# A change to a kernel

A Trainium2 kernel in raw Bass. Each change is traced through the code before it is run; then its result is given, and at the end why.

## The inputs

From the reference program:

~~~python
D_MODEL = 1024
BATCH = 1
SEQ = 256
DEPTH = 1
EPS = 1e-6
ROPE_THETA = 10000.0
Q_BLOCK = 128
A_HEADS = 8
A_HEAD_DIM = 64
A_WIDTH = A_HEADS * A_HEAD_DIM
MOBA_BLOCK = 256
MOBA_TOPK = 3
B_HEADS = 8
B_NOPE = 64
B_ROPE = 32
B_QK = B_NOPE + B_ROPE
B_V = 64
B_Q_RANK = 384
B_KV_RANK = 256
B_WIDTH = B_HEADS * B_V
D_FF = 4 * D_MODEL
IN_SPLITS = (A_WIDTH, A_WIDTH, A_WIDTH, B_Q_RANK, B_KV_RANK, B_ROPE, D_MODEL, D_MODEL)
IN_WIDTH = sum(IN_SPLITS)
kernel_name = "hybrid_gated_moba_mla_block"
_drawn_inputs = setup_inputs
def setup_inputs(seed: int = 0) -> dict:
    key = jax.random.key(seed)
    ks = jax.random.split(key, 15)
    def dense(k, fan_in, shape):
        return jax.random.normal(k, shape, jnp.float32) * fan_in ** -0.5
    def gain(k, shape):
        return 1.0 + 0.02 * jax.random.normal(k, shape, jnp.float32)
    return {
        "x": jax.random.normal(ks[0], (BATCH, SEQ, D_MODEL), jnp.float32),
        "g_mix": gain(ks[1], (DEPTH, D_MODEL)),
        "w_in": dense(ks[2], D_MODEL, (DEPTH, D_MODEL, IN_WIDTH)),
        "b_gate": 0.02 * jax.random.normal(ks[3], (DEPTH, 2, D_MODEL), jnp.float32),
        "g_cq": gain(ks[4], (DEPTH, B_Q_RANK)),
        "w_q_up": dense(ks[5], B_Q_RANK, (DEPTH, B_Q_RANK, B_HEADS * B_QK)),
        "g_ckv": gain(ks[6], (DEPTH, B_KV_RANK)),
        "w_kv_up": dense(ks[7], B_KV_RANK, (DEPTH, B_KV_RANK, B_HEADS * (B_NOPE + B_V))),
        "w_o_a": dense(ks[8], A_WIDTH, (DEPTH, A_WIDTH, D_MODEL)),
        "w_o_b": dense(ks[9], B_WIDTH, (DEPTH, B_WIDTH, D_MODEL)),
        "w_out": dense(ks[10], D_MODEL, (DEPTH, D_MODEL, D_MODEL)),
        "g_mlp": gain(ks[11], (DEPTH, D_MODEL)),
        "w_ff1": dense(ks[12], D_MODEL, (DEPTH, D_MODEL, D_FF)),
        "w_ff2": dense(ks[13], D_FF, (DEPTH, D_FF, D_MODEL)),
        "g_final": gain(ks[14], (D_MODEL,)),
    }
def setup_inputs(seed=0):
    import zlib
    import numpy as np
    out = dict(_drawn_inputs(seed))
    spreads = {}
    factors = {'g_mix': 8.0, 'b_gate': 8.0, 'g_cq': 8.0, 'g_ckv': 8.0, 'g_mlp': 9.054, 'g_final': 8.278}
    for name, (base, spread) in spreads.items():
        noise = np.random.default_rng([zlib.crc32(name.encode()), seed]).standard_normal(out[name].shape)
        drawn = base * np.exp(spread * noise) if base else spread * noise
        out[name] = jnp.asarray(drawn.astype(out[name].dtype))
    for name, factor in factors.items():
        out[name] = (out[name] * factor).astype(out[name].dtype)
    return out
~~~

## The kernel

This version passes the check below. Parts that the changes do not touch are left out, as marked.

~~~python
from contextlib import ExitStack
import numpy as np
import concourse.bass as bass
from concourse import mybir
F32 = mybir.dt.float32
F32R = mybir.dt.float32r
BF16 = mybir.dt.bfloat16
ALU = mybir.AluOpType
ACT = mybir.ActivationFunctionType
AX_X = mybir.AxisListType.X
P = 128
SEQ, D = 256, 1024
TT = SEQ // P
KT = D // P
A_HEADS, A_DIM = 8, 64
A_WIDTH = A_HEADS * A_DIM
B_HEADS, B_NOPE, B_ROPE, B_V = 8, 64, 32, 64
B_QK = B_NOPE + B_ROPE
Q_RANK, KV_RANK = 384, 256
D_FF = 4 * D
EPS = 1e-6
ROPE_THETA = 10000.0
SCALE_A = float(A_DIM) ** -0.5
SCALE_B = float(B_QK) ** -0.5
MASKED = -3.0e38
HALF = 512
COL_QA, COL_KA, COL_VA = 0, A_WIDTH, 2 * A_WIDTH
COL_CQ = 3 * A_WIDTH
COL_CKV = COL_CQ + Q_RANK
CKV_W = KV_RANK + B_ROPE
COL_GATE = COL_CKV + CKV_W
CQ, CKV, KA, QA, VA, QB0, QB1, KVB0, KVB1, GATE0 = range(10)
NGATE = 2 * D // HALF
CHUNKS = GATE0 + NGATE
SHAPE = {CQ: (Q_RANK, KT), CKV: (CKV_W, KT), KA: (HALF, KT), QA: (HALF, KT), VA: (HALF, KT),
         QB0: (4 * B_QK, 3), QB1: (4 * B_QK, 3), KVB0: (HALF, 2), KVB1: (HALF, 2)}
SHAPE.update({GATE0 + n: (HALF, KT) for n in range(NGATE)})
SLOTS = 4
SLOT_W = 2048
UNITS_OF = {}
# ... lines 41 to 45 left out
U_GATE = UNITS_OF[GATE0][0]
U_WO = _u
U_OUT = U_WO + 4
U_FF = U_OUT + 4
FF_CHUNKS = D_FF // HALF
UNITS = U_FF + 4 * FF_CHUNKS
AHEAD = SLOTS - 1
HEAD_ORDER = (0, 2, 4, 6, 1, 3, 5, 7)
GROUPS = [(path, t, HEAD_ORDER[h:h + (4 >> t)]) for path in range(2) for t in range(TT)
          for h in range(0, 8, 4 >> t)]
NG = len(GROUPS)
G_SLOT = 1
STEPS = 4 * NGATE
O_GROUP = [max(g for g in range(NG) if GROUPS[g][:2] == (path, t)) for path in range(2) for t in range(TT)]
O_STEP = [g + G_SLOT + 3 for g in O_GROUP]
QK_BANK = (7, 4, 5, 6)
Y_BANK = (2, 0, 2, 0)
WARM_UP = 36
ROW_BANK = (2, 3, 0, 1)
def rope_tables(dim):
    half = dim // 2
    inv = np.power(np.float32(ROPE_THETA), -np.arange(half, dtype=np.float32) / np.float32(half))
    ang = np.arange(SEQ, dtype=np.float32)[:, None] * inv.astype(np.float32)[None, :]
    cos, sin = np.cos(ang).astype(np.float32), np.sin(ang).astype(np.float32)
    c = np.concatenate([cos, cos], axis=1).reshape(TT, P, dim).transpose(1, 0, 2)
    s = np.concatenate([-sin, sin], axis=1).reshape(TT, P, dim).transpose(1, 0, 2)
    return np.ascontiguousarray(np.stack([c, s], axis=1))
def hybrid_block(nc, x, g_mix, w_in, b_gate, g_cq, w_q_up, g_ckv, w_kv_up, w_o_a, w_o_b, w_out,
# ... lines 74 to 82 left out
    with ExitStack() as ctx:
        def sb(name, shape, dt):
            return ctx.enter_context(nc.sbuf_tensor(name, shape, dt))
        def sem(name):
            return ctx.enter_context(nc.semaphore(name))
# ... lines 88 to 100 left out
        rows = sb("rows", [P, 4, HALF], F32)
        prob = sb("prob", [P, 4, HALF], F32)
# ... lines 103 to 107 left out
        ident_h = sb("ident_h", [P, P], BF16)
        causal = sb("causal", [P, P], BF16)
# ... lines 110 to 114 left out
        negmax = sb("negmax", [P, NG, 4], F32)
        rowsum = sb("rowsum", [P, 4, 8], F32)
        rrow = sb("rrow", [P, 4, 8], F32)
        ps = ctx.enter_context(nc.psum_tensor("ps", [P, 8, HALF], F32))
        N_MIX, N_CQ, N_CKV, N_MLP, N_FIN = 0, 2, 4, 6, 8
        R_QA, R_QB = 10, 12
        SSQ_MLP, SSQ_FIN = 6, 10
# ... lines 122 to 160 left out
        qkT_ready = sem("qkT_ready")
        scored = sem("scored")
        max_ready = sem("max_ready")
        p_ready = sem("p_ready")
        p_turned = sem("p_turned")
        pT_ready = sem("pT_ready")
        pv_done = sem("pv_done")
        rrow_ready = sem("rrow_ready")
        o_rows = sem("o_rows")
        o_turned = sem("o_turned")
        oT_hi_done = sem("oT_hi_done")
        oT_lo_done = sem("oT_lo_done")
        gate_lin = sem("gate_lin")
        gate_done = sem("gate_done")
        y_done = sem("y_done")
        m_part = sem("m_part")
# ... lines 177 to 198 left out
        ACT_READ = {CQ: (lat_rows, 2), CKV: (lat_rows, 4), VA: (act_read, 2), QB0: (rows_act, 2),
                    QB1: (rows_act, 4), KVB0: (rows_act, 6), KVB1: (rows_act, 8)}
        DVE_READ = {CKV: (krope_done, 2), KA: (rows_dve, 2), QA: (rows_dve, 4), QB0: (rows_dve, 6),
                    QB1: (rows_dve, 8)}
        DVE_READ.update({GATE0 + q: (gate_lin, TT * (q + 1)) for q in range(NGATE)})
        def used(u):
            for c in range(CHUNKS):
                first, n, _ = UNITS_OF[c]
                if first <= u < first + n:
                    if u < first + n - 1:
                        return chunk_half, 1 + sum(UNITS_OF[b][1] == 2 for b in range(c))
                    return chunk_done, TT * (c + 1)
            if u < U_OUT:
                return y_done, 4 + u - U_WO + 1
            if u < U_FF:
                return mix_done, 3 + (u - U_OUT) // 2
            return (u_done, 2) if u < U_FF + 2 else (w2_used, u - U_FF - 1)
        def bcast(ap, n):
            return ap.unsqueeze(1).broadcast_to([P, n, ap.shape[-1]])
        def unit_source(u):
# ... lines 219 to 234 left out
        def unit_width(u):
            if u >= U_FF:
                return SLOT_W
            s = unit_source(u).shape
            return s[1] * s[2]
# ... lines 240 to 242 left out
            def load_unit(u):
                s, src = u % SLOTS, unit_source(u)
                dst = raw[:, s, 0:unit_width(u)].rearrange("p (k n) -> p k n", k=src.shape[1])
                if u >= SLOTS:
                    sp.wait_ge(wlo_ready, 2 * (u - SLOTS) + 2)
                if u == 0:
                    half = src.shape[1] // 2
                    sp.dma_start(dst[:, 0:half, :], src[:, 0:half, :]).then_inc(first_landed, 16)
                    dst, src = dst[:, half:, :], src[:, half:, :]
                sp.dma_start(dst, src).then_inc(raw_landed[s], 16)
            def load_ff(c, j):
                s = (U_FF + j) % SLOTS
                sp.wait_ge(wlo_ready, (c * 8) + 2 * (U_FF + j - SLOTS) + 2)
                if j < 2:
                    src = w1_v[:, :, bass.ds(c * HALF + j * 256, 256)]
                    dst = raw[:, s, :].rearrange("p (k n) -> p k n", k=KT)
                else:
                    src = w_ff2[0, bass.ds(c * HALF + (j - 2) * 256, 256), :].rearrange(
                        "(f p) n -> p f n", p=P)
                    dst = raw[:, s, :].rearrange("p (k n) -> p k n", k=2)
                sp.dma_start(dst, src).then_inc(raw_landed[s], 16)
# ... lines 264 to 278 left out
        def _(pool):
            pool.memset(ident[:, :], 0.0).then_inc(zeroed, 1)
            pool.memset(ident_h[:, :], 0.0).then_inc(zeroed, 1)
            pool.memset(causal[:, :], 0.0).then_inc(zeroed, 1)
            pool.memset(neg_half[:, :], -0.5).then_inc(zeroed, 1)
            pool.wait_ge(zeroed, 4)
            for m in (ident, ident_h):
                pool.affine_select(out=m[:, :], in_=m[:, :], compare_op=ALU.not_equal, fill=1.0, base=0,
# ... lines 287 to 289 left out
            with nc.allow_non_contiguous_dma(reason="columns of gains, a few KB"):
                pool.dma_start(gcol[:, KT:KT + 3], g_cq[0].rearrange("(k p) -> p k", p=P)).then_inc(gcol_landed, 16)
                pool.dma_start(gcol[:, KT + 3:KT + 5], g_ckv[0].rearrange("(k p) -> p k", p=P)).then_inc(gcol_landed, 16)
            pool.dma_start(tab_a[:, :, :, :], rope_a).then_inc(tab_landed, 16)
            pool.dma_start(tab_b[:, :, :, :], rope_b).then_inc(tab_landed, 16)
            n_var = [0]
            n_rstd = [0]
            def inverse_root(src, dst, w, width, rest=EPS):
                pool.tensor_scalar(var[:, dst:dst + w], src, 1.0 / width, rest, ALU.mult,
                                   ALU.add).then_inc(var_done, 1)
                n_var[0] += 1
                pool.wait_ge(var_done, n_var[0])
                pool.tensor_tensor(rstd[:, dst:dst + w], var[:, dst:dst + w], neg_half[:, 0:w],
                                   ALU.pow).then_inc(rstd_done, 1)
                n_rstd[0] += 1
                pool.wait_ge(rstd_done, n_rstd[0])
            def scaled(src, dst, factor):
                pool.tensor_scalar(rstd[:, dst:dst + TT], rstd[:, src:src + TT], factor, None,
                                   ALU.mult).then_inc(rstd_done, 1)
                n_rstd[0] += 1
            pool.wait_ge(ssq_done, 2)
            inverse_root(ssq[:, N_MIX:N_MIX + TT], N_MIX, TT, D)
            scaled(N_MIX, R_QA, SCALE_A)
            pool.wait_ge(ssq_done, 4)
            inverse_root(ssq[:, N_CQ:N_CQ + TT], N_CQ, TT, Q_RANK)
            scaled(N_CQ, R_QB, SCALE_B)
            pool.wait_ge(ssq_done, 6)
            inverse_root(ssq[:, N_CKV:N_CKV + TT], N_CKV, TT, KV_RANK)
            pool.wait_ge(latT, 3)
            b_row = b_gate[0].rearrange("a d -> (a d)")
            for t in range(TT):
                pool.dma_start(gates[:, t, :], b_row.partition_broadcast(P)).then_inc(bias_landed, 16)
            pool.wait_ge(scored, NG)
            pool.dma_start(g_mlp_row, g_mlp[0].partition_broadcast(P)).then_inc(grow_landed, 16)
            pool.dma_start(g_fin_row, g_final.partition_broadcast(P)).then_inc(grow_landed, 16)
            for base, src, dst in ((6, SSQ_MLP, N_MLP), (10, SSQ_FIN, N_FIN)):
                for t in range(TT):
                    first = ssq[:, src + 2 * t:src + 2 * t + 1]
                    pool.wait_ge(ssq_done, base + 2 * t + 1)
                    pool.tensor_scalar(var[:, 10:11], first, 1.0 / D, EPS, ALU.mult, ALU.add).then_inc(var_done, 1)
                    n_var[0] += 1
                    pool.wait_ge(var_done, n_var[0])
                    pool.wait_ge(ssq_done, base + 2 * t + 2)
                    inverse_root(ssq[:, src + 2 * t + 1:src + 2 * t + 2], dst + t, 1, D, var[:, 10:11])
        RSTD_MIX, RSTD_QA, RSTD_CQ, RSTD_QB, RSTD_CKV, RSTD_MLP, RSTD_FIN = 1, 2, 3, 4, 5, 6, 8
        @block.scalar
        def _(act):
            def copy(dst, src, scale=1.0):
                return nc.scalar.activation(dst, src, ACT.Copy, scale=scale)
            def high(u, h):
                s, w = u % SLOTS, unit_width(u) // 2
                if u == 0:
                    act.wait_ge((first_landed, raw_landed[0])[h], 16)
                elif h == 0:
                    act.wait_ge(raw_landed[s], 16 * (u // SLOTS + 1))
                    if u >= SLOTS:
                        act.wait_ge(*used(u - SLOTS))
                copy(whi[:, s, h * w:(h + 1) * w], raw[:, s, h * w:(h + 1) * w]).then_inc(whi_ready, 1)
            def high_unit(u):
                high(u, 0)
                high(u, 1)
            def squares(src, n, col, junk):
                nc.scalar.activation(junk, src, ACT.Square, accum_out=ssq[:, col:col + 1]).then_inc(ssq_done, 1)
            def chunk(c, t):
                act.wait_ge(chunk_done, TT * c + t + 1)
                return ps[:, 2 * (c % 2) + t, 0:SHAPE[c][0]]
            def qkT_copy(e):
                act.wait_ge(qk_turned, e + 1)
                bank = QK_BANK[e % 4]
                src = ps[:, bank, :].rearrange("p (b s) -> p b s", b=4)
                if e < 4:
                    which, t = 1 - e // 2, e % 2
                    copy(qkT_a[:, which, :, t * P:(t + 1) * P], src).then_inc(qkT_ready, 1)
                else:
                    which, c, t = (e - 4) // 4, (e - 4) % 4 // 2, e % 2
                    copy(qkT_b[0:B_QK, which, 4 * c:4 * c + 4, t * P:(t + 1) * P],
                         src[0:B_QK, :, :]).then_inc(qkT_ready, 1)
            def up_rows(c, t):
                src = chunk(c, t).rearrange("p (h n) -> p h n", h=4)
# ... lines 369 to 382 left out
            def up_both(c):
                up_rows(c, 0)
                up_rows(c, 1)
# ... lines 386 to 448 left out
            def exps(g):
                path, t, heads = GROUPS[g]
                keys = P * (t + 1)
                act.wait_ge(max_ready, g + 1)
                if g >= 2:
                    act.wait_ge(p_turned, g - 1)
                for i, h in enumerate(heads):
                    e = nc.scalar.activation(prob[:, g % 2, i * keys:(i + 1) * keys],
                                             ps[:, 4 + g % 2, i * keys:(i + 1) * keys], ACT.Exp,
                                             bias=negmax[:, g, i:i + 1],
                                             accum_out=rowsum[:, 2 * path + t, h:h + 1])
                e.then_inc(p_ready, 1)
            def tanh_rows(q):
                for t in range(TT):
                    act.wait_ge(gate_lin, TT * q + t + 1)
                    nc.scalar.activation(gates[:, t, q * HALF:(q + 1) * HALF],
                                         gates[:, t, q * HALF:(q + 1) * HALF], ACT.Tanh,
                                         scale=0.5).then_inc(gate_done, 1)
            def oT_high(j):
                path, t = divmod(j, 2)
                act.wait_ge(o_turned, j + 1)
                copy(oT_hi[:, path, :, t * P:(t + 1) * P],
                     ps[:, 6, :].rearrange("p (b s) -> p b s", b=4)).then_inc(oT_hi_done, 1)
            for s in range(STEPS):
                if s == 0:
                    up_both(KVB1)
                if s < 2:
                    qkT_copy(8 + 2 * s)
                    qkT_copy(9 + 2 * s)
# ... lines 478 to 485 left out
            def turned_high(j, done, ready, t, half, scale=1.0):
                act.wait_ge(done, j + 1)
                copy(xT_hi[:, 4 * half:4 * half + 4, t * P:(t + 1) * P],
                     ps[:, 4 + j, :].rearrange("p (b s) -> p b s", b=4), scale).then_inc(ready, 1)
# ... lines 490 to 497 left out
            turned_high(3, m_turned, mT_hi, 1, 1, 0.5)
            def res_squares(i, done, col):
                act.wait_ge(done, i + 1)
                t, n = divmod(i, 2)
                squares(xs[:, t, n * HALF:(n + 1) * HALF], HALF, col + i, prob[:, i, :])
# ... lines 503 to 515 left out
            def high_ff(c, j, h):
                s = (U_FF + j) % SLOTS
                if h == 0:
                    act.wait_ge(raw_landed[s], c * 16 + 16 * ((U_FF + j) // SLOTS + 1))
                    if j == 3:
                        act.wait_ge(w2_used, c * 2)
                    elif j < 6:
                        act.wait_ge(u_done, c * 2 + j - 3)
                    else:
                        act.wait_ge(w2_used, c * 2 + 1)
                w = SLOT_W // 2
                copy(whi[:, s, h * w:(h + 1) * w], raw[:, s, h * w:(h + 1) * w]).then_inc(whi_ready, 1)
            def relu(c, p):
                act.wait_ge(u_done, c * 2 + p + 1)
                nc.scalar.activation(prob[:, p, :], ps[:, 4 + p, :], ACT.Relu).then_inc(u_relu, 1)
            def u_high(c, p):
                act.wait_ge(u_sq, c * 2 + p + 1)
                copy(lat_hi[:, 2 * p:2 * p + 2, :].rearrange("p a b -> p (a b)"), prob[:, 2 + p, :])\
                    .then_inc(uT_hi_done, 1)
            def mlp_chunk(c, last=False):
                high_ff(c, 3, 0)
                high_ff(c, 3, 1)
# ... lines 538 to 559 left out
            def final_half(t):
                act.wait_ge(fin_scaled, 2 * t + 2)
                act.wait_ge(rstd_done, RSTD_FIN + t)
                copy(final_rows[:, t, HALF:D], final_rows[:, t, HALF:D],
                     rstd[:, N_FIN + t:N_FIN + t + 1]).then_inc(fin_rows_act, 1)
# ... lines 565 to 572 left out
        def _(dve):
            def low(u, h):
                s, w = u % SLOTS, unit_width(u) // 2
                dve.wait_ge(whi_ready, 2 * u + h + 1)
                nc.vector.tensor_tensor(wlo[:, s, h * w:(h + 1) * w], raw[:, s, h * w:(h + 1) * w],
                                        whi[:, s, h * w:(h + 1) * w].bitcast(F32),
                                        ALU.subtract).then_inc(wlo_ready, 1)
            def low_unit(u):
                low(u, 0)
                low(u, 1)
            def chunk(c, t):
                dve.wait_ge(chunk_done, TT * c + t + 1)
                return ps[:, 2 * (c % 2) + t, 0:SHAPE[c][0]]
            n_rot = [0]
            def rotate(src, dst, tab, t, r, heads, dim, tmp_a, tmp_b, done, before):
                if before:
                    dve.wait_ge(done, before)
# ... lines 590 to 597 left out
                nc.vector.scalar_tensor_tensor(out=b[:, :, half:dim], in0=src[:, :, 0:half], scalar=r,
                                               in1=sin[:, :, half:dim], op0=ALU.mult,
                                               op1=ALU.mult).then_inc(rope_part, 1)
                n_rot[0] += 1
                dve.wait_ge(rope_part, n_rot[0])
                nc.vector.tensor_tensor(dst, a, b, ALU.add).then_inc(done, 1)
            def rotate_a(c):
                for t in range(TT):
                    src = chunk(c, t).rearrange("p (h n) -> p h n", h=A_HEADS)
                    col = (N_MIX if c == KA else R_QA) + t
                    slot = 2 * (c - KA) + t
                    rotate(src, rows[:, slot, :].rearrange("p (h n) -> p h n", h=A_HEADS), tab_a, t,
                           rstd[:, col:col + 1], A_HEADS, A_DIM, prob[:, 0, :],
                           prob[:, 1, :], rows_dve, slot)
            def rotate_qb(c):
                for t in range(TT):
                    src = chunk(c, t).rearrange("p (h n) -> p h n", h=4)[:, :, B_NOPE:B_QK]
                    slot = 2 * (c - QB0) + t
                    dve.wait_ge(rows_act, slot + 1)
                    dst = rows[:, slot, 0:4 * B_QK].rearrange("p (h n) -> p h n", h=4)[:, :, B_NOPE:B_QK]
                    rotate(src, dst, tab_b, t, rstd[:, R_QB + t:R_QB + t + 1], 4, B_ROPE,
                           prob[:, 0, 0:4 * B_ROPE], prob[:, 1, 0:4 * B_ROPE], rows_dve, 4 + slot)
            def spread_kb(c):
                for t in range(TT):
                    slot = 2 * (c - KVB0) + t
                    dve.wait_ge(qk_turned, 4 + slot + 1)
                    dst = rows[:, slot, 0:4 * B_QK].rearrange("p (h n) -> p h n", h=4)[:, :, B_NOPE:B_QK]
                    nc.vector.tensor_copy(dst, bcast(k_rope[:, t, :], 4)).then_inc(rows_dve, 1)
            dve.wait_ge(gmix_landed, 16)
            for k in range(KT):
                dve.wait_ge(xT_hi_done, k // 2 * 2 + 2)
                nc.vector.scalar_tensor_tensor(out=xT_lo[:, k, :],
                                               in0=ps[:, 4 + k // 2, (k % 2) * SEQ:(k % 2 + 1) * SEQ],
                                               scalar=gcol[:, k:k + 1], in1=xT_hi[:, k, :].bitcast(F32),
                                               op0=ALU.mult, op1=ALU.subtract).then_inc(xT_lo_done, 1)
                if k in (1, 3):
                    low(0, k // 2)
# ... lines 635 to 645 left out
            for k in range(5):
                dve.wait_ge(latT_hi, min(k // 2 * 2 + 2, 5))
                nc.vector.scalar_tensor_tensor(out=lat_lo[:, k, :],
                                               in0=ps[:, 4 + k // 2, (k % 2) * SEQ:(k % 2 + 1) * SEQ],
                                               scalar=gcol[:, KT + k:KT + k + 1],
                                               in1=lat_hi[:, k, :].bitcast(F32),
                                               op0=ALU.mult, op1=ALU.subtract).then_inc(latT_lo, 1)
            low_unit(8)
            rotate_a(KA)
# ... lines 655 to 665 left out
            low_unit(15)
            dve.wait_ge(krope_done, 2)
            spread_kb(KVB0)
            low_unit(16)
            def row_max(g):
                path, t, heads = GROUPS[g]
                dve.wait_ge(scored, g + 1)
                nc.vector.tensor_reduce(negmax[:, g, 0:len(heads)],
                                        ps[:, 4 + g % 2, :].rearrange("p (h k) -> p h k", h=len(heads)),
                                        AX_X, ALU.max, negate=True).then_inc(max_ready, 1)
            def pT_copy(g):
                dve.wait_ge(p_turned, g + 1)
                if g >= 2:
                    dve.wait_ge(pv_done, g - 1)
                nc.vector.tensor_copy(prob[:, 2 + g % 2, :], ps[:, 6, :]).then_inc(pT_ready, 1)
            def o_norm(j):
                g_last = O_GROUP[j]
                dve.wait_ge(p_ready, g_last + 1)
                nc.vector.reciprocal(rrow[:, j, :], rowsum[:, j, :]).then_inc(rrow_ready, 1)
                dve.wait_ge(rrow_ready, j + 1)
                dve.wait_ge(pv_done, g_last + 1)
                nc.vector.tensor_tensor(rows[:, j, :].rearrange("p (h n) -> p h n", h=8),
                                        ps[:, 7, :].rearrange("p (h n) -> p h n", h=8),
                                        rrow[:, j, :].unsqueeze(2).broadcast_to([P, 8, 64]),
                                        ALU.mult).then_inc(o_rows, 1)
            def oT_low(j):
                path, t = divmod(j, 2)
                dve.wait_ge(oT_hi_done, j + 1)
                nc.vector.tensor_tensor(oT_lo[:, path, :, t * P:(t + 1) * P],
                                        ps[:, 6, :].rearrange("p (b s) -> p b s", b=4),
                                        oT_hi[:, path, :, t * P:(t + 1) * P].bitcast(F32),
                                        ALU.subtract).then_inc(oT_lo_done, 1)
            def gate_rows(q):
                for t in range(TT):
                    g = gates[:, t, q * HALF:(q + 1) * HALF]
                    nc.vector.scalar_tensor_tensor(out=g, in0=chunk(GATE0 + q, t),
                                                   scalar=rstd[:, N_MIX + t:N_MIX + t + 1], in1=g,
                                                   op0=ALU.mult, op1=ALU.add).then_inc(gate_lin, 1)
            for s in range(STEPS):
                if s == 0:
                    spread_kb(KVB1)
                if s in O_STEP:
                    oT_low(O_STEP.index(s))
                if 0 <= s - G_SLOT < NG:
                    row_max(s - G_SLOT)
                if s - G_SLOT - 2 in O_GROUP:
                    o_norm(O_GROUP.index(s - G_SLOT - 2))
                if 0 <= s - G_SLOT - 1 < NG:
                    pT_copy(s - G_SLOT - 1)
                low(U_GATE + AHEAD + s // 2, s % 2)
                if s % 4 == 1 and s > 1:
                    if s == 5:
                        dve.wait_ge(bias_landed, 32)
                    gate_rows(s // 4 - 1)
            gate_rows(NGATE - 1)
            def gated(i):
                t, n = divmod(i, 2)
                if i:
                    dve.wait_ge(m_rows, i)
                for path in range(2):
                    q = 2 * path + n
                    dve.wait_ge(gate_done, TT * q + t + 1)
                    dve.wait_ge(y_done, 2 * i + path + 1)
                    m = nc.vector.scalar_tensor_tensor(out=prob[:, path, :],
                                                       in0=gates[:, t, q * HALF:(q + 1) * HALF],
# ... lines 731 to 736 left out
            def turned_low(j, hi_done, ready, t, half, scale):
                dve.wait_ge(hi_done, j + 1)
                nc.vector.scalar_tensor_tensor(out=xT_lo[:, 4 * half:4 * half + 4, t * P:(t + 1) * P],
                                               in0=ps[:, 4 + j, :].rearrange("p (b s) -> p b s", b=4),
                                               scalar=scale,
                                               in1=xT_hi[:, 4 * half:4 * half + 4, t * P:(t + 1) * P].bitcast(F32),
                                               op0=ALU.mult, op1=ALU.subtract).then_inc(ready, 1)
            low_unit(25)
            gated(0)
# ... lines 746 to 756 left out
            def residual(i, done, ready):
                t, n = divmod(i, 2)
                dve.wait_ge(done, i + 1)
                xr = xs[:, t, n * HALF:(n + 1) * HALF]
                nc.vector.tensor_tensor(xr, ps[:, ROW_BANK[i], :], xr, ALU.add).then_inc(ready, 1)
            def h_norm(t):
                if t == 0:
                    dve.wait_ge(grow_landed, 32)
                dve.wait_ge(rstd_done, RSTD_MLP + t)
                dve.wait_ge(m_turned, 2 * t + 2)
                nc.vector.scalar_tensor_tensor(out=rows[:, 2 * t:2 * t + 2, :].rearrange("p a b -> p (a b)"),
                                               in0=xs[:, t, :], scalar=rstd[:, N_MLP + t:N_MLP + t + 1],
                                               in1=g_mlp_row, op0=ALU.mult, op1=ALU.mult)\
                    .then_inc(h_rows, 1)
# ... lines 771 to 788 left out
            def low_ff(c, j, h):
                s, w = (U_FF + j) % SLOTS, SLOT_W // 2
                dve.wait_ge(whi_ready, c * 8 + 2 * (U_FF + j) + h + 1)
                nc.vector.tensor_tensor(wlo[:, s, h * w:(h + 1) * w], raw[:, s, h * w:(h + 1) * w],
                                        whi[:, s, h * w:(h + 1) * w].bitcast(F32),
                                        ALU.subtract).then_inc(wlo_ready, 1)
            def square(c, p):
                dve.wait_ge(u_relu, c * 2 + p + 1)
                nc.vector.scalar_tensor_tensor(out=prob[:, 2 + p, :], in0=ps[:, 4 + p, :], scalar=0.0,
                                               in1=prob[:, p, :], op0=ALU.max, op1=ALU.mult)\
                    .then_inc(u_sq, 1)
            def u_low(c, p):
                dve.wait_ge(uT_hi_done, c * 2 + p + 1)
                nc.vector.tensor_tensor(lat_lo[:, 2 * p:2 * p + 2, :].rearrange("p a b -> p (a b)"),
                                        prob[:, 2 + p, :],
                                        lat_hi[:, 2 * p:2 * p + 2, :].rearrange("p a b -> p (a b)").bitcast(F32),
                                        ALU.subtract).then_inc(uT_lo_done, 1)
            def mlp_chunk(c, last=False):
                low_ff(c, 3, 0)
                low_ff(c, 3, 1)
# ... lines 809 to 832 left out
            def final_scaled(i):
                t, n = divmod(i, 2)
                dve.wait_ge(fin_res, i + 1)
                cols = slice(n * HALF, (n + 1) * HALF)
                nc.vector.tensor_tensor(final_rows[:, t, cols], xs[:, t, cols], g_fin_row[:, cols],
                                        ALU.mult).then_inc(fin_scaled, 1)
            def final_half(t):
                dve.wait_ge(fin_scaled, 2 * t + 1)
                dve.wait_ge(rstd_done, RSTD_FIN + t)
                nc.vector.tensor_scalar(final_rows[:, t, 0:HALF], final_rows[:, t, 0:HALF],
                                        rstd[:, N_FIN + t:N_FIN + t + 1], None, ALU.mult)\
                    .then_inc(fin_rows, 1)
# ... lines 845 to 853 left out
        def _(pe):
            def product(dst, a_hi, a_lo, b_hi, b_lo, start, stop):
                nc.tensor.matmul(dst, a_hi, b_hi, start=start, stop=False)
                nc.tensor.matmul(dst, a_hi, b_lo, start=False, stop=False)
                return nc.tensor.matmul(dst, a_lo, b_hi, start=False, stop=stop)
            def turn(bank, srcs, width, done):
                for b, src in enumerate(srcs):
                    m = nc.tensor.transpose(ps[0:width, bank, b * P:(b + 1) * P], src, ident[:, :])
                m.then_inc(done, 1)
            def blocks(ap, w=P):
                return [ap[:, b * w:(b + 1) * w] for b in range(4)]
            def proj(c, k):
                first, n, kts = UNITS_OF[c]
                w, kn = SHAPE[c]
                u = first + k // kts
                if k % kts == 0:
                    pe.wait_ge(wlo_ready, 2 * u + (1 if kts % 2 == 0 else 2))
                elif kts % 2 == 0 and k % kts == kts // 2:
                    pe.wait_ge(wlo_ready, 2 * u + 2)
                if k == 0 and c - 2 in ACT_READ:
                    pe.wait_ge(*ACT_READ[c - 2])
                if k == 0 and c - 2 in DVE_READ:
                    pe.wait_ge(*DVE_READ[c - 2])
                up = QB0 <= c <= KVB1
                a_hi, a_lo, k0 = (lat_hi, lat_lo, 0 if c < KVB0 else 3) if up else (xT_hi, xT_lo, 0)
                for t in range(TT):
                    m = product(ps[:, 2 * (c % 2) + t, 0:w],
                                a_hi[:, k0 + k, t * P:(t + 1) * P], a_lo[:, k0 + k, t * P:(t + 1) * P],
                                whi[:, u % SLOTS, k % kts * w:(k % kts + 1) * w],
                                wlo[:, u % SLOTS, k % kts * w:(k % kts + 1) * w],
                                k == 0, k == kn - 1)
                    if k == kn - 1:
                        m.then_inc(chunk_done, 1)
                if k % kts == kts - 1 and k < kn - 1:
                    m.then_inc(chunk_half, 1)
            def proj_all(c, start=0, end=None):
                for k in range(start, SHAPE[c][1] if end is None else end):
                    proj(c, k)
            def turn_qk(e):
                slot = e % 4
                pe.wait_ge(rows_dve, e + 1)
                if e >= 4:
                    pe.wait_ge(rows_act, e - 4 + 1)
                    pe.wait_ge(qkT_ready, e - 3)
                    turn(QK_BANK[e % 4], blocks(rows[:, slot, 0:4 * B_QK], B_QK), B_QK, qk_turned)
                else:
                    turn(QK_BANK[e % 4], blocks(rows[:, slot, :]), P, qk_turned)
            def turn_latents():
                pe.wait_ge(lat_rows, 4)
                tiles = [cq_rows[:, :, k * P:(k + 1) * P] for k in range(3)] + \
                        [ckv_rows[:, :, k * P:(k + 1) * P] for k in range(2)]
                turn(4, [tiles[k][:, t, :] for k in (0, 1) for t in range(TT)], P, latT)
                turn(5, [tiles[k][:, t, :] for k in (2, 3) for t in range(TT)], P, latT)
                turn(6, [tiles[k][:, t, :] for k in (4,) for t in range(TT)], P, latT)
# ... lines 908 to 934 left out
            turn_qk(4)
            turn_qk(5)
            proj_all(KVB0)
            turn_qk(6)
            turn_qk(7)
            proj_all(KVB1)
            def scores(g):
                path, t, heads = GROUPS[g]
                keys, bank = P * (t + 1), 4 + g % 2
                if g < 2:
                    pe.wait_ge(qkT_ready, (10, 11)[g])
                else:
                    pe.wait_ge(p_ready, g - 1)
                if g == NG // 2:
                    pe.wait_ge(qkT_ready, 12)
                for i, h in enumerate(heads):
                    dst = ps[:, bank, i * keys:(i + 1) * keys]
                    if path == 0:
                        b = h % 2 * A_DIM
                        q, k = (qkT_a[b:b + A_DIM, w, h // 2, :] for w in range(2))
                    else:
                        q, k = (qkT_b[0:B_QK, w, h, :] for w in range(2))
                    nc.tensor.matmul(dst, q[:, t * P:(t + 1) * P], k[:, 0:keys], start=True, stop=False)
                    m = nc.tensor.matmul(dst[:, t * P:keys], ident_h[:, :], causal[:, :], start=False, stop=True)
                m.then_inc(scored, 1)
            def turn_p(g):
                pe.wait_ge(p_ready, g + 1)
                if g == 0:
                    pe.wait_ge(qkT_ready, 12)
                else:
                    pe.wait_ge(pT_ready, g)
                if g - 2 in O_GROUP:
                    pe.wait_ge(oT_lo_done, O_GROUP.index(g - 2) + 1)
                turn(6, blocks(prob[:, g % 2, :]), P, p_turned)
            def values(g):
                path, t, heads = GROUPS[g]
                pe.wait_ge(pT_ready, g + 1)
                if g == 0:
                    pe.wait_ge(act_read, 2)
                if g == NG // 2:
                    pe.wait_ge(rows_act, 8)
                if g - 1 in O_GROUP:
                    pe.wait_ge(o_rows, O_GROUP.index(g - 1) + 1)
                v = (v_a, v_b)[path]
                for i, h in enumerate(heads):
                    for kb in range(t + 1):
                        b = i * (t + 1) + kb
                        m = nc.tensor.matmul(ps[:, 7, h * 64:(h + 1) * 64], prob[:, 2 + g % 2, b * P:(b + 1) * P],
                                             v[:, kb, h * 64:(h + 1) * 64], start=(kb == 0), stop=(kb == t))
                m.then_inc(pv_done, 1)
            def turn_o(j):
                pe.wait_ge(o_rows, j + 1)
                pe.wait_ge(pT_ready, min(O_GROUP[j] + 2, NG))
                turn(6, blocks(rows[:, j, :]), P, o_turned)
            for s in range(STEPS):
                c, k = GATE0 + s // 4, 2 * (s % 4)
                if s == 1:
                    turn_qk(10)
                    turn_qk(11)
                if 0 < s - G_SLOT < NG:
                    scores(s - G_SLOT)
                proj(c, k)
                if s == 0:
                    turn_qk(8)
                    turn_qk(9)
                if 0 <= s - G_SLOT - 1 < NG:
                    turn_p(s - G_SLOT - 1)
                if s == G_SLOT:
                    scores(0)
                proj(c, k + 1)
                if 0 <= s - G_SLOT - 1 < NG:
                    values(s - G_SLOT - 1)
                if s + 1 in O_STEP:
                    turn_o(O_STEP.index(s + 1))
            def mixer_out(i):
                t, n = divmod(i, 2)
                for path in range(2):
                    u = U_WO + 2 * n + path
                    if t == 0:
                        pe.wait_ge(wlo_ready, 2 * u + 2)
                    if path == 0:
                        if i == 0:
                            pe.wait_ge(oT_lo_done, 4)
                            pe.wait_ge(gate_lin, TT * (NGATE - 1))
                        elif i == 1:
                            pe.wait_ge(gate_lin, TT * NGATE)
                        else:
                            pe.wait_ge(m_part, i - 1)
                    for k in range(4):
                        m = product(ps[:, Y_BANK[i] + path, :], oT_hi[:, path, k, t * P:(t + 1) * P],
                                    oT_lo[:, path, k, t * P:(t + 1) * P],
                                    whi[:, u % SLOTS, k * HALF:(k + 1) * HALF],
                                    wlo[:, u % SLOTS, k * HALF:(k + 1) * HALF], k == 0, k == 3)
                    m.then_inc(y_done, 1)
            def turn_m(i):
                pe.wait_ge(m_rows, i + 1)
                if i == 0:
                    pe.wait_ge(p_ready, NG)
                turn(4 + i, blocks(rows[:, i, :]), P, m_turned)
            def out_proj(i, k0, k1):
                t, n = divmod(i, 2)
                for k in range(k0, k1):
                    u = U_OUT + 2 * n + k // 4
                    if t == 0 and k % 4 == 0:
                        pe.wait_ge(wlo_ready, 2 * u + 2)
                    m = product(ps[:, ROW_BANK[i], :], xT_hi[:, k, t * P:(t + 1) * P], xT_lo[:, k, t * P:(t + 1) * P],
                                whi[:, u % SLOTS, k % 4 * HALF:(k % 4 + 1) * HALF],
                                wlo[:, u % SLOTS, k % 4 * HALF:(k % 4 + 1) * HALF], k == 0, k == KT - 1)
                if k1 == KT:
                    m.then_inc(mix_done, 1)
# ... lines 1045 to 1060 left out
            def turn_h(t):
                pe.wait_ge(h_rows, t + 1)
                for half in range(2):
                    turn(4 + 2 * t + half, blocks(rows[:, 2 * t + half, :]), P, h_turned)
            turn_h(0)
            out_proj(3, 0, KT)
            def mlp_in(p):
                s = (U_FF + p) % SLOTS
                for f in range(2):
                    for k in range(KT):
                        w = slice(k * 256 + f * P, k * 256 + (f + 1) * P)
                        m = product(ps[:, 4 + p, f * SEQ:(f + 1) * SEQ], whi[:, s, w], wlo[:, s, w],
                                    xT_hi[:, k, :], xT_lo[:, k, :], k == 0, k == KT - 1)
                return m
            def mlp_out_tile(t, p, order, first, end):
                s = (U_FF + 2 + p) % SLOTS
                for f, n in order:
                    w = slice(f * D + n * HALF, f * D + (n + 1) * HALF)
                    a = (slice(None), 2 * p + f, slice(t * P, (t + 1) * P))
                    m = product(ps[:, ROW_BANK[2 * t + n], :], lat_hi[a], lat_lo[a], whi[:, s, w], wlo[:, s, w],
                                first and p == 0 and f == 0, end and f == 1)
                    if end and f == 1:
                        m.then_inc(ff_done, 1)
                return m
            def mlp_out(c, p, last):
                pe.wait_ge(wlo_ready, c * 8 + 2 * (U_FF + 2 + p) + 2)
                pe.wait_ge(uT_lo_done, c * 2 + p + 1)
                end = last and p == 1
                for t in range(TT):
                    m = mlp_out_tile(t, p, [(f, n) for n in range(2) for f in range(2)] if end else
                                     [(f, n) for f in range(2) for n in range(2)], False, end)
                if not end:
                    m.then_inc(w2_used, 1)
            def mlp_in_rows(t, p, k0=0, k1=KT):
                s = (U_FF + p) % SLOTS
                for k in range(k0, k1):
                    w = slice(k * 256, (k + 1) * 256)
                    m = product(ps[:, 4 + t, p * 256:(p + 1) * 256], xT_hi[:, k, t * P:(t + 1) * P],
                                xT_lo[:, k, t * P:(t + 1) * P], whi[:, s, w], wlo[:, s, w], k == 0, k == KT - 1)
                if p == 1 and k1 == KT:
                    m.then_inc(u_done, 1)
            def turn_u(t):
                pe.wait_ge(u_sq, t + 1)
                turn(6 + t, blocks(prob[:, 2 + t, :]), P, u_turned)
# ... lines 1105 to 1130 left out
            def mlp_chunk(c, last):
                for p in range(2):
                    pe.wait_ge(wlo_ready, c * 8 + 2 * (U_FF + p) + 2)
                    mlp_in(p).then_inc(u_done, 1)
                for p in range(2):
                    mlp_out(c, p, last)
# ... lines 1137 to 1139 left out
_INS = ["x", "g_mix", "w_in", "b_gate", "g_cq", "w_q_up", "g_ckv", "w_kv_up", "w_o_a", "w_o_b", "w_out",
        "g_mlp", "w_ff1", "w_ff2", "g_final"]
_OUTS = [((1, SEQ, D), "float32")]
def kernel(**inputs):
# ... lines 1144 to 1149 left out
    for name, value in given:
        a = np.ascontiguousarray(value)
        arrays[f"in_{name}_dram"] = a
        args.append(nc.dram_tensor(f"in_{name}_dram", a.shape, mybir.dt.from_np(a.dtype), kind="ExternalInput").ap())
    for i, (shape, dtype) in enumerate(_OUTS):
        dt = mybir.dt.from_np(np.dtype(dtype))
        args.append(nc.dram_tensor(f"out_{i}_dram", shape, dt, kind="ExternalOutput").ap())
# ... lines 1157 to 1160 left out
~~~

## The check

Each version is built for the chip and then run in the instruction-level simulator with its race detector on. The run must end, and the outputs must be finite and agree with the reference within bounds. A version can fail by a data race, a semaphore race, a deadlock, NaN or inf, wrong values, a read of memory that it has not written, or a refusal by the build. The simulator fills memory that was never written with NaN and refuses most reads of bytes that still belong to an earlier tile. The race detector takes semaphore waits and drains, with what follows from them, as order. Queue order serves between TensorE's matmuls and transposes, except in the row-tile case below; on another engine it does not order a compute instruction's write after an earlier compute instruction's read, whatever the distance. It also counts as data races, when nothing orders them, two engines on one PSUM bank and 32-partition quadrant, reads included; two matmuls from different row tiles of one tiling mode into one bank and quadrant; and two Pool instructions in which different Q7 cores both read or both write the same 16 partitions, the cores being counted from each operand's start partition. A wait on an engine's compute instruction covers its earlier compute instructions. Most reads of SBUF or PSUM bytes last written under another tensor's name are refused, padding included.

## Change 1, to the kernel above

~~~diff
--- before.py
+++ after.py
@@ -50,14 +50,16 @@
 FF_CHUNKS = D_FF // HALF
 UNITS = U_FF + 4 * FF_CHUNKS
 AHEAD = SLOTS - 1
-HEAD_ORDER = (0, 2, 4, 6, 1, 3, 5, 7)
-GROUPS = [(path, t, HEAD_ORDER[h:h + (4 >> t)]) for path in range(2) for t in range(TT)
+GROUPS = [(path, t, range(h, h + (4 >> t))) for path in range(2) for t in range(TT)
           for h in range(0, 8, 4 >> t)]
 NG = len(GROUPS)
 G_SLOT = 1
 STEPS = 4 * NGATE
+S_BANK = 4
+S_HALF = HALF // 2
 O_GROUP = [max(g for g in range(NG) if GROUPS[g][:2] == (path, t)) for path in range(2) for t in range(TT)]
-O_STEP = [g + G_SLOT + 3 for g in O_GROUP]
+O_STEP = [g + G_SLOT + 2 for g in O_GROUP]
+O_BANK = 7
 QK_BANK = (7, 4, 5, 6)
 Y_BANK = (2, 0, 2, 0)
 WARM_UP = 36
@@ -166,8 +168,7 @@
         pT_ready = sem("pT_ready")
         pv_done = sem("pv_done")
         rrow_ready = sem("rrow_ready")
-        o_rows = sem("o_rows")
-        o_turned = sem("o_turned")
+        p_scaled = sem("p_scaled")
         oT_hi_done = sem("oT_hi_done")
         oT_lo_done = sem("oT_lo_done")
         gate_lin = sem("gate_lin")
@@ -319,7 +320,7 @@
             b_row = b_gate[0].rearrange("a d -> (a d)")
             for t in range(TT):
                 pool.dma_start(gates[:, t, :], b_row.partition_broadcast(P)).then_inc(bias_landed, 16)
-            pool.wait_ge(scored, NG)
+            pool.wait_ge(scored, NG // 2)
             pool.dma_start(g_mlp_row, g_mlp[0].partition_broadcast(P)).then_inc(grow_landed, 16)
             pool.dma_start(g_fin_row, g_final.partition_broadcast(P)).then_inc(grow_landed, 16)
             for base, src, dst in ((6, SSQ_MLP, N_MLP), (10, SSQ_FIN, N_FIN)):
@@ -453,8 +454,9 @@
                 if g >= 2:
                     act.wait_ge(p_turned, g - 1)
                 for i, h in enumerate(heads):
+                    col = g % 2 * S_HALF + i // 2 * keys
                     e = nc.scalar.activation(prob[:, g % 2, i * keys:(i + 1) * keys],
-                                             ps[:, 4 + g % 2, i * keys:(i + 1) * keys], ACT.Exp,
+                                             ps[:, S_BANK + i % 2, col:col + keys], ACT.Exp,
                                              bias=negmax[:, g, i:i + 1],
                                              accum_out=rowsum[:, 2 * path + t, h:h + 1])
                 e.then_inc(p_ready, 1)
@@ -466,9 +468,9 @@
                                          scale=0.5).then_inc(gate_done, 1)
             def oT_high(j):
                 path, t = divmod(j, 2)
-                act.wait_ge(o_turned, j + 1)
+                act.wait_ge(pv_done, O_GROUP[j] + 1)
                 copy(oT_hi[:, path, :, t * P:(t + 1) * P],
-                     ps[:, 6, :].rearrange("p (b s) -> p b s", b=4)).then_inc(oT_hi_done, 1)
+                     ps[:, O_BANK, :].rearrange("p (b s) -> p b s", b=4)).then_inc(oT_hi_done, 1)
             for s in range(STEPS):
                 if s == 0:
                     up_both(KVB1)
@@ -669,30 +671,32 @@
             low_unit(16)
             def row_max(g):
                 path, t, heads = GROUPS[g]
-                dve.wait_ge(scored, g + 1)
-                nc.vector.tensor_reduce(negmax[:, g, 0:len(heads)],
-                                        ps[:, 4 + g % 2, :].rearrange("p (h k) -> p h k", h=len(heads)),
+                dve.wait_ge(scored, g // 2 + 1)
+                cols = slice(g % 2 * S_HALF, (g % 2 + 1) * S_HALF)
+                nc.vector.tensor_reduce(negmax[:, g, 0:len(heads)].rearrange("p (j b) -> p b j", b=2),
+                                        ps[:, S_BANK:S_BANK + 2, cols]
+                                        .rearrange("p b (j k) -> p b j k", j=len(heads) // 2),
                                         AX_X, ALU.max, negate=True).then_inc(max_ready, 1)
             def pT_copy(g):
                 dve.wait_ge(p_turned, g + 1)
                 if g >= 2:
                     dve.wait_ge(pv_done, g - 1)
                 nc.vector.tensor_copy(prob[:, 2 + g % 2, :], ps[:, 6, :]).then_inc(pT_ready, 1)
-            def o_norm(j):
-                g_last = O_GROUP[j]
-                dve.wait_ge(p_ready, g_last + 1)
-                nc.vector.reciprocal(rrow[:, j, :], rowsum[:, j, :]).then_inc(rrow_ready, 1)
-                dve.wait_ge(rrow_ready, j + 1)
-                dve.wait_ge(pv_done, g_last + 1)
-                nc.vector.tensor_tensor(rows[:, j, :].rearrange("p (h n) -> p h n", h=8),
-                                        ps[:, 7, :].rearrange("p (h n) -> p h n", h=8),
-                                        rrow[:, j, :].unsqueeze(2).broadcast_to([P, 8, 64]),
-                                        ALU.mult).then_inc(o_rows, 1)
+            def p_scale(g):
+                path, t, heads = GROUPS[g]
+                keys, n = P * (t + 1), len(heads)
+                r = rrow[:, 2 * path + t, heads[0]:heads[0] + n]
+                dve.wait_ge(p_ready, g + 1)
+                nc.vector.reciprocal(r, rowsum[:, 2 * path + t, heads[0]:heads[0] + n]).then_inc(rrow_ready, 1)
+                dve.wait_ge(rrow_ready, g + 1)
+                p = prob[:, g % 2, :].rearrange("p (h k) -> p h k", h=n)
+                nc.vector.tensor_tensor(p, p, r.unsqueeze(2).broadcast_to([P, n, keys]),
+                                        ALU.mult).then_inc(p_scaled, 1)
             def oT_low(j):
                 path, t = divmod(j, 2)
                 dve.wait_ge(oT_hi_done, j + 1)
                 nc.vector.tensor_tensor(oT_lo[:, path, :, t * P:(t + 1) * P],
-                                        ps[:, 6, :].rearrange("p (b s) -> p b s", b=4),
+                                        ps[:, O_BANK, :].rearrange("p (b s) -> p b s", b=4),
                                         oT_hi[:, path, :, t * P:(t + 1) * P].bitcast(F32),
                                         ALU.subtract).then_inc(oT_lo_done, 1)
             def gate_rows(q):
@@ -708,11 +712,11 @@
                     oT_low(O_STEP.index(s))
                 if 0 <= s - G_SLOT < NG:
                     row_max(s - G_SLOT)
-                if s - G_SLOT - 2 in O_GROUP:
-                    o_norm(O_GROUP.index(s - G_SLOT - 2))
                 if 0 <= s - G_SLOT - 1 < NG:
                     pT_copy(s - G_SLOT - 1)
                 low(U_GATE + AHEAD + s // 2, s % 2)
+                if 0 <= s - G_SLOT < NG:
+                    p_scale(s - G_SLOT)
                 if s % 4 == 1 and s > 1:
                     if s == 5:
                         dve.wait_ge(bias_landed, 32)
@@ -938,33 +942,37 @@
             turn_qk(6)
             turn_qk(7)
             proj_all(KVB1)
-            def scores(g):
-                path, t, heads = GROUPS[g]
-                keys, bank = P * (t + 1), 4 + g % 2
-                if g < 2:
-                    pe.wait_ge(qkT_ready, (10, 11)[g])
+            def scores(pair):
+                path, t, _ = GROUPS[2 * pair]
+                keys = P * (t + 1)
+                heads = [h for g in (2 * pair, 2 * pair + 1) for h in GROUPS[g][2]]
+                if pair == 0:
+                    pe.wait_ge(qkT_ready, 11)
                 else:
-                    pe.wait_ge(p_ready, g - 1)
-                if g == NG // 2:
+                    pe.wait_ge(p_ready, 2 * pair)
+                if pair == NG // 4:
                     pe.wait_ge(qkT_ready, 12)
+                n = HALF // keys
+                for b in range(2):
+                    dst = ps[:, S_BANK + b, :].rearrange("p (j k) -> p j k", j=n)[:, :, t * P:keys]
+                    nc.tensor.matmul(dst, ident_h[:, :], bcast(causal[:, :], n), start=True, stop=False,
+                                     skip_group_check=True)
                 for i, h in enumerate(heads):
-                    dst = ps[:, bank, i * keys:(i + 1) * keys]
+                    dst = ps[:, S_BANK + i % 2, i // 2 * keys:(i // 2 + 1) * keys]
                     if path == 0:
                         b = h % 2 * A_DIM
                         q, k = (qkT_a[b:b + A_DIM, w, h // 2, :] for w in range(2))
                     else:
                         q, k = (qkT_b[0:B_QK, w, h, :] for w in range(2))
-                    nc.tensor.matmul(dst, q[:, t * P:(t + 1) * P], k[:, 0:keys], start=True, stop=False)
-                    m = nc.tensor.matmul(dst[:, t * P:keys], ident_h[:, :], causal[:, :], start=False, stop=True)
+                    m = nc.tensor.matmul(dst, q[:, t * P:(t + 1) * P], k[:, 0:keys], start=False, stop=True,
+                                         skip_group_check=True)
                 m.then_inc(scored, 1)
             def turn_p(g):
-                pe.wait_ge(p_ready, g + 1)
+                pe.wait_ge(p_scaled, g + 1)
                 if g == 0:
                     pe.wait_ge(qkT_ready, 12)
                 else:
                     pe.wait_ge(pT_ready, g)
-                if g - 2 in O_GROUP:
-                    pe.wait_ge(oT_lo_done, O_GROUP.index(g - 2) + 1)
                 turn(6, blocks(prob[:, g % 2, :]), P, p_turned)
             def values(g):
                 path, t, heads = GROUPS[g]
@@ -974,25 +982,24 @@
                 if g == NG // 2:
                     pe.wait_ge(rows_act, 8)
                 if g - 1 in O_GROUP:
-                    pe.wait_ge(o_rows, O_GROUP.index(g - 1) + 1)
+                    pe.wait_ge(oT_lo_done, O_GROUP.index(g - 1) + 1)
                 v = (v_a, v_b)[path]
-                for i, h in enumerate(heads):
+                for i in range(0, len(heads), 2):
                     for kb in range(t + 1):
-                        b = i * (t + 1) + kb
-                        m = nc.tensor.matmul(ps[:, 7, h * 64:(h + 1) * 64], prob[:, 2 + g % 2, b * P:(b + 1) * P],
-                                             v[:, kb, h * 64:(h + 1) * 64], start=(kb == 0), stop=(kb == t))
+                        for j in (i, i + 1):
+                            h, b = heads[j], j * (t + 1) + kb
+                            m = nc.tensor.matmul(ps[h % 2 * 64:h % 2 * 64 + 64, O_BANK, h // 2 * P:(h // 2 + 1) * P],
+                                                 v[:, kb, h * 64:(h + 1) * 64],
+                                                 prob[:, 2 + g % 2, b * P:(b + 1) * P],
+                                                 start=(kb == 0), stop=(kb == t))
                 m.then_inc(pv_done, 1)
-            def turn_o(j):
-                pe.wait_ge(o_rows, j + 1)
-                pe.wait_ge(pT_ready, min(O_GROUP[j] + 2, NG))
-                turn(6, blocks(rows[:, j, :]), P, o_turned)
             for s in range(STEPS):
                 c, k = GATE0 + s // 4, 2 * (s % 4)
                 if s == 1:
                     turn_qk(10)
                     turn_qk(11)
-                if 0 < s - G_SLOT < NG:
-                    scores(s - G_SLOT)
+                if 0 < s - G_SLOT < NG and (s - G_SLOT) % 2 == 0:
+                    scores((s - G_SLOT) // 2)
                 proj(c, k)
                 if s == 0:
                     turn_qk(8)
@@ -1004,8 +1011,6 @@
                 proj(c, k + 1)
                 if 0 <= s - G_SLOT - 1 < NG:
                     values(s - G_SLOT - 1)
-                if s + 1 in O_STEP:
-                    turn_o(O_STEP.index(s + 1))
             def mixer_out(i):
                 t, n = divmod(i, 2)
                 for path in range(2):
~~~

### Trace

1. Hunks in order.
   - `HEAD_ORDER` is replaced by natural ranges, and `S_BANK`, `S_HALF` and `O_BANK` are added. `O_STEP` becomes g+3.
   - Semaphores `o_rows` and `o_turned` go, and `p_scaled` comes.
   - Pool waits for `scored` at NG//2.
   - `exps` reads banks 4 and 5 by `i % 2`. `oT_high` waits on `pv_done` and reads bank 7.
   - `row_max` reads two banks, `o_norm` becomes `p_scale` on `prob` and `rrow`, and `oT_low` reads bank 7.
   - The DVE loop calls `p_scale` after `low`.
   - PE `scores` works on pairs with the mask first, `turn_p` waits on `p_scaled`, `values` writes a transposed result into bank 7, and `turn_o` goes.

2. Counts. Each path has two groups of four heads (t=0) and four of two heads (t=1), so NG = 12. `O_GROUP` = 1, 5, 7, 11 and `O_STEP` = 4, 8, 10, 14, all below STEPS = 16. There are six pairs: (0,1) t=0, (2,3) and (4,5) t=1, then (6,7), (8,9), (10,11) on path 1. Every pair lies within one path and t. `pair == NG // 4` is 3, which is group 6, the first of path 1. `scored` ends at 6, so Pool's wait still means that all score products are done.

3. Layout of the scores. For pair 0, head i goes to bank 4 + i%2, columns i//2*128. Group 1's local head 0 is pair index 4, at column 256, and `col = g % 2 * S_HALF + i // 2 * keys` gives 256. For pair 1, keys = 256: group 3's local heads 0 and 1 are pair indices 2 and 3, column 256 in banks 4 and 5; `exps` reads the same. `row_max` yields [b, j] and writes through "(j b) -> b j", so entry 2j+b is head i. The t=1 shape is [P,2,1,256] into [P,2,1]. The bank step is an element step inside the partition, which is a legal later dimension.

4. Does mask first, scores second accumulate correctly? The mask matmul has `start=True`. The Trainium skill's PSUM page says this clears the bits over the whole 2 KiB bank for the written quadrants and sets them only on addressed columns. For t=0, n=4, all 512 columns get the mask and each score adds. For t=1, n=2, columns 128..255 and 384..511 get it; columns 0..127 and 256..383 are left clear, so the `start=False` score overwrites there and adds on the diagonal block. No later `start=True` hits the bank within the pair. The moving operand `bcast(causal[:, :], n)` is [P,n,P], matching the destination.

5. Row tiles. Path 0 contracts 64 rows from partition h%2*64. In every pair h%2 equals i%2, since each group starts at an even head. Bank 4 therefore sees only the row tile at 0 and bank 5 only the one at 64. The 128-row mask is another tiling mode, issued on the same PE queue. Path 1 starts at row 0 for both banks.

6. Do ACT and DVE meet in banks 4 and 5, now that both groups of a pair share them? `exps(0)` waits for `max_ready` 1, so `row_max(0)` is over. The next DVE access to the banks is `row_max(1)` at s=2. Before it, at s=1, `p_scale(0)` executes `dve.wait_ge(p_ready, g + 1)`, so `exps(0)` has ended. The same holds for a middle group: `row_max(5)` at s=6 follows `p_scale(4)` at s=5. PE's next pair waits `p_ready` at 2*pair, after both groups' exps, each of which followed its row_max. Thus the three engines are serialised.
   The first pair waits for `qkT_ready` 11, which covers copies 8, 9 and 10, thus banks 7, 4 and 5. Bank 6 (copy 11) is guarded by 12 in `turn_p(0)`.

7. `p_scale`. `rowsum[:, 2*path+t, h]` is written by `exps(g)`, whose increment is on the last head. The slice `heads[0]:heads[0]+n` is contiguous with the new ranges. The reciprocal's consumer waits for `rrow_ready` g+1, one increment per call. The product is in place with exact overlap, shape [P,4,128] or [P,2,256]. `turn_p(g)` waits for `p_scaled` g+1. `exps(g)` overwriting the slot waits for `p_turned` g-1, which follows the scaling of g-2. The probabilities are thus normalised before the value product, which equals dividing afterwards.

8. `values`. Stationary `v[:, kb, h*64:...]` is [128 keys, 64], and moving is transposed prob block j*(t+1)+kb, [128 keys, 128 queries]. The result is 64 features by 128 queries at partitions h%2*64, columns h//2*128. Block k then holds heads 2k and 2k+1, row index h*64+d, as the former transpose of `rows` produced.
   For t=1 the order is even kb0 start, odd kb0 start, even kb1, odd kb1. Could the odd start clear the even group's bits? The clear covers only the written quadrants: 0 and 1 for even heads, 2 and 3 for odd. Per that same page, groups in different quadrants of one bank are independent. The next even head starts only after the previous one stopped. Row tiles are full 128 here, and output partition 64 is a legal column tile.

9. Bank 7 turnover. `oT_high(0)` waits for `pv_done` 2, `oT_low(0)` for `oT_hi_done` 1, and `values(2)` for `oT_lo_done` 1 because g-1 = 1 is in `O_GROUP`. Likewise `values(6)` waits for 2 and `values(8)` for 3. After `values(11)`, `mixer_out(0)` waits for `oT_lo_done` 4. Bank 6 now has only `turn_p` and `pT_copy`, chained by `pT_ready` g, so dropping the old `oT_lo_done` wait from `turn_p` leaves nothing uncovered. `rows` loses o_norm and turn_o; its last PE reads (turn_qk 10, 11) precede turn_p on PE, which DVE waits for before `gated`.

10. Cycles. At s=3: PE scores(1) needs exps(1) from ACT s=2; DVE row_max(2) needs scores(1); pT_copy(1) needs turn_p(1), which needs p_scale(1) from DVE s=2; p_scale(2) needs exps(2), which needs turn_p(0) from PE s=2. At s=4: oT_high(0) needs values(1), end of PE s=3; oT_low(0) precedes row_max(3), and values(2) ends the PE step. At s=14 oT_high(3) needs values(11) from s=13. Nothing points forward.
    ACT's calls of exps, high, oT_high and tanh_rows are left out. In the passing code oT_low(0) stood before row_max in one step too, so oT_high must stand before exps there. A tanh_rows ahead of exps in the same step as its gate_rows would close a cycle through p_scale; the unseen lines decide that, and nothing printed suggests it.

11. Weighing. No race, bad index or wrong layout emerged. The riskiest new access is DVE and ACT both reading banks 4 and 5 within a pair, closed by `dve.wait_ge(p_ready, g + 1)` in `p_scale` ahead of the next `row_max`. Remaining doubt lies in the left-out ACT order and in the treatment of two open groups in different quadrants of bank 7. The forecast is that the version passes.

Verdict before the run: it passes the check (chance of passing: 86 in 100).

### Result

The version passed the check. It also gave the right result on a Trainium2 chip.

## Why change 1 passed

A near version failed with a data race:

~~~text
PsumBankConflict: PSUM bank conflict (core 0): PE WRITE(ps) and the earlier PE WRITE(ps) both use PSUM bank 4, partitions 0-31, and nothing orders them: the earlier instruction is PE instruction #429 and engine PE is only synchronized with PE instructions through #408. PSUM collision: two Tensor Engine matmuls from different row tiles (stationary operands at SBUF partitions 0 and 64, tiling mode 64x128) write the same PSUM bank quadrant (partitions 0-127 and 0-127) without ordering. The PE array runs different row tiles of one tiling mode concurrently; on trn2 this is NRT error 1004 (PSUM_COLLISION) at 4 or more fp32 columns per matmul and silently wrong sums at 1-2 columns.
[cut]
~~~

From that version to this one (the hunks that bear on the fault; one other is left out):

~~~diff
--- before.py
+++ after.py
@@ -56,4 +56,6 @@
 G_SLOT = 1
 STEPS = 4 * NGATE
+S_BANK = 4
+S_HALF = HALF // 2
 O_GROUP = [max(g for g in range(NG) if GROUPS[g][:2] == (path, t)) for path in range(2) for t in range(TT)]
 O_STEP = [g + G_SLOT + 2 for g in O_GROUP]
@@ -453,6 +455,7 @@
                     act.wait_ge(p_turned, g - 1)
                 for i, h in enumerate(heads):
+                    col = g % 2 * S_HALF + i // 2 * keys
                     e = nc.scalar.activation(prob[:, g % 2, i * keys:(i + 1) * keys],
-                                             ps[:, 4 + g % 2, i * keys:(i + 1) * keys], ACT.Exp,
+                                             ps[:, S_BANK + i % 2, col:col + keys], ACT.Exp,
                                              bias=negmax[:, g, i:i + 1],
                                              accum_out=rowsum[:, 2 * path + t, h:h + 1])
@@ -669,7 +672,9 @@
             def row_max(g):
                 path, t, heads = GROUPS[g]
-                dve.wait_ge(scored, g + 1)
-                nc.vector.tensor_reduce(negmax[:, g, 0:len(heads)],
-                                        ps[:, 4 + g % 2, :].rearrange("p (h k) -> p h k", h=len(heads)),
+                dve.wait_ge(scored, g // 2 + 1)
+                cols = slice(g % 2 * S_HALF, (g % 2 + 1) * S_HALF)
+                nc.vector.tensor_reduce(negmax[:, g, 0:len(heads)].rearrange("p (j b) -> p b j", b=2),
+                                        ps[:, S_BANK:S_BANK + 2, cols]
+                                        .rearrange("p b (j k) -> p b j k", j=len(heads) // 2),
                                         AX_X, ALU.max, negate=True).then_inc(max_ready, 1)
             def pT_copy(g):
@@ -938,15 +943,21 @@
             turn_qk(7)
             proj_all(KVB1)
-            def scores(g):
-                path, t, heads = GROUPS[g]
-                keys, bank = P * (t + 1), 4 + g % 2
-                if g < 2:
-                    pe.wait_ge(qkT_ready, (10, 11)[g])
+            def scores(pair):
+                path, t, _ = GROUPS[2 * pair]
+                keys = P * (t + 1)
+                heads = [h for g in (2 * pair, 2 * pair + 1) for h in GROUPS[g][2]]
+                if pair == 0:
+                    pe.wait_ge(qkT_ready, 11)
                 else:
-                    pe.wait_ge(p_ready, g - 1)
-                if g == NG // 2:
+                    pe.wait_ge(p_ready, 2 * pair)
+                if pair == NG // 4:
                     pe.wait_ge(qkT_ready, 12)
+                n = HALF // keys
+                for b in range(2):
+                    dst = ps[:, S_BANK + b, :].rearrange("p (j k) -> p j k", j=n)[:, :, t * P:keys]
+                    nc.tensor.matmul(dst, ident_h[:, :], bcast(causal[:, :], n), start=True, stop=False,
+                                     skip_group_check=True)
                 for i, h in enumerate(heads):
-                    dst = ps[:, bank, i * keys:(i + 1) * keys]
+                    dst = ps[:, S_BANK + i % 2, i // 2 * keys:(i // 2 + 1) * keys]
                     if path == 0:
                         b = h % 2 * A_DIM
@@ -954,6 +965,6 @@
                     else:
                         q, k = (qkT_b[0:B_QK, w, h, :] for w in range(2))
-                    nc.tensor.matmul(dst, q[:, t * P:(t + 1) * P], k[:, 0:keys], start=True, stop=False)
-                    m = nc.tensor.matmul(dst[:, t * P:keys], ident_h[:, :], causal[:, :], start=False, stop=True)
+                    m = nc.tensor.matmul(dst, q[:, t * P:(t + 1) * P], k[:, 0:keys], start=False, stop=True,
+                                         skip_group_check=True)
                 m.then_inc(scored, 1)
             def turn_p(g):
@@ -988,6 +999,6 @@
                     turn_qk(10)
                     turn_qk(11)
-                if 0 < s - G_SLOT < NG:
-                    scores(s - G_SLOT)
+                if 0 < s - G_SLOT < NG and (s - G_SLOT) % 2 == 0:
+                    scores((s - G_SLOT) // 2)
                 proj(c, k)
                 if s == 0:
~~~

The easiest place to break was the pair of score banks on path 0. There the key and query slices start at partition `b = h % 2 * A_DIM`, that is 0 or 64, so consecutive heads are matmuls from two row tiles.

The near version wrote all heads of a group into one bank, `4 + g % 2`. With natural head order that put an even and an odd head side by side in one bank. Its message names the rule: two matmuls from different row tiles (partitions 0 and 64, mode 64x128) wrote bank 4 with nothing ordering them. The PSUM page states the same rule for the chip.

The passing version writes `ps[:, S_BANK + i % 2, i // 2 * keys:(i // 2 + 1) * keys]`. Every group starts at an even head, so i%2 equals h%2: on path 0 the scores in bank 4 come only from row tile 0 and those in bank 5 only from row tile 64. The readers follow with `S_BANK + i % 2` in `exps` and the two-bank slice in `row_max`.

Sharing both banks between the two groups of a pair is safe because `p_scale` waits `p_ready` g+1 before the next `row_max`, and `scores` waits `p_ready` 2*pair. The mask matmul opens each bank with `start=True`, and every score then uses `start=False`, so no later clear wipes a neighbour's bits.

The trace in hindsight. The forecast was right. Step 5 decided it: it matched i%2 to h%2 and gave each bank one row tile, which removes the near version's very fault; step 6 closed the new sharing of the banks between readers. Step 10 rested partly on the left-out ACT loop, and its guess about where `oT_high` and `tanh_rows` stand is settled only so far as the run ended without deadlock. The doubt about two groups open in different quadrants of bank 7 is settled too: the result was right in the simulator and on the chip.

To carry over. When attention heads sit at partitions 0 and 64 and their order or bank changes, check for each PSUM bank which row tiles write it, and that every reader's bank and column follow the new layout.
